# A change to a kernel

A Trainium2 kernel in raw Bass. Each change is traced through the code before it is run; then its result is given, and at the end why.

## The inputs

From the reference program:

~~~python
D_MODEL = 1024
BATCH = 1
SEQ = 512
DEPTH = 2
GRID_W = 64
CTX_LEN = 256
HEAD_DIM = 64
N_HEADS_A = 8
N_KV_A = 2
N_HEADS_B = 8
N_KV_B = 2
BRANCH_WIDTH = 512
CONV_K = 3
WINDOW = 128
Q_BLOCK = 128
N_BRANCH = 3
N_EXPERTS = 16
EXPERT_HIDDEN = 1024
CAPACITY_FACTOR = 2
ROPE_BASE = 10000.0
EPS = 1e-6
NEG_INF = -1e30
KV_A = N_KV_A * HEAD_DIM
KV_B = N_KV_B * HEAD_DIM
KV_END = 2 * KV_A + 2 * KV_B
OFF_QA = KV_END
OFF_QB = OFF_QA + N_HEADS_A * HEAD_DIM
OFF_CONV = OFF_QB + N_HEADS_B * HEAD_DIM
OFF_GATE = OFF_CONV + 3 * BRANCH_WIDTH
PROJ_WIDTH = OFF_GATE + N_BRANCH * D_MODEL
DEPTH_2 = 1
A_HEADS = D_MODEL // (2 * HEAD_DIM)
A_KV_HEADS = max(1, A_HEADS // 4)
A_WINDOW = 128
B_HEADS = D_MODEL // (2 * HEAD_DIM)
B_PATTERNS = ((128, 1), (512, 4), (2048, 16))
BLOCK = 128
ROPE_THETA = 10000.0
NEG = -1e30
A_WIDTH = A_HEADS * HEAD_DIM
A_KV_WIDTH = A_KV_HEADS * HEAD_DIM
B_WIDTH = B_HEADS * HEAD_DIM
MIX_WIDTH = A_WIDTH + B_WIDTH
IN_WIDTH = sum(IN_SPLITS)
def setup_inputs(seed=0):
    out = dict(first_inputs(seed))
    for name, value in second_inputs(seed + 1).items():
        if name != "x":
            out[name + "_2"] = value
    return out
def setup_inputs(seed=0):
    import zlib
    import numpy as np
    out = dict(_drawn_inputs(seed))
    spreads = {}
    factors = {'ctx': 3.119,
     'g_mix': 4.549,
     'g_ffn': 5.887,
     'qg_a': 8.0,
     'kg_a': 8.0,
     'qg_b': 8.0,
     'kg_b': 8.0,
     'sink_b': 8.0,
     'norm_gain_2': 2.706,
     'q_norm_a_2': 8.0,
     'k_norm_a_2': 8.0,
     'sinks_a_2': 8.0,
     'q_norm_b_2': 8.0,
     'k_norm_b_2': 8.0}
    for name, (base, spread) in spreads.items():
        noise = np.random.default_rng([zlib.crc32(name.encode()), seed]).standard_normal(out[name].shape)
        drawn = base * np.exp(spread * noise) if base else spread * noise
        out[name] = __import__('jax').numpy.asarray(drawn.astype(out[name].dtype))
    for name, factor in factors.items():
        out[name] = (out[name] * factor).astype(out[name].dtype)
    return out
~~~

## The kernel

This version passes the check below. Parts that the changes do not touch are left out, as marked.

~~~python
from contextlib import ExitStack
import numpy as np
import concourse.bass as bass
from concourse import mybir
F32 = mybir.dt.float32
ALU = mybir.AluOpType
ACT = mybir.ActivationFunctionType
AX = mybir.AxisListType
P = 128
D = 1024
KD = D // P
NX, NC = 512, 256
# ... lines 13 to 24 left out
RING = 6
MORE = 13
# ... lines 27 to 75 left out
        self.sem, self.at = sem, {k: n + 1 for n, k in enumerate(keys)}
        assert len(self.at) == len(keys)
def program(nc, x, c, ctx_in, c_ctx, w_ada, b_ada, g_mix, g_ffn, w_in, qg_a, kg_a, qg_b, kg_b, sink_b, conv_w,
            w_branch, w_out, w_router, w_e_gate, w_e_up, w_e_down, norm_gain_2, w_in_2, q_norm_a_2, k_norm_a_2,
            sinks_a_2, q_norm_b_2, k_norm_b_2, w_out_2, consts, out):
    with ExitStack() as stack:
        def sb(name, shape):
            return stack.enter_context(nc.sbuf_tensor(name, shape, F32))
        def sem(name):
            return stack.enter_context(nc.semaphore(name))
# ... lines 86 to 93 left out
        vbuf = sb("vbuf", [P, 2560])
# ... lines 95 to 176 left out
        weight_sums = [four(b) for b in (kbuf[:, D:D + 512], vbuf[:, 2 * D:2 * D + 512], pr[:].rearrange("p k t -> p (k t)")[:, D:D + 512])]
# ... lines 178 to 218 left out
        w_full = [sem(f"weights_landed{i}") for i in range(RING + MORE)]
        full = [sem(f"psum_full{i}") for i in range(5)]
        free = [sem(f"psum_free{i}") for i in range(5)]
        act_step, dve_step = sem("act_step"), sem("dve_step")
# ... lines 223 to 328 left out
        def with_modulation(l, jobs):
            if l > 0:
                return jobs
            def long(j):
                return {"hsum": 0, "wsum": 0, "gate2": 2}.get(j[0], 1)
# ... lines 334 to 338 left out
            for j in jobs:
# ... lines 340 to 343 left out
                if j[0] == "wsum" or j[0] == "branch" and j[3] % 2:
# ... lines 345 to 379 left out
        def plan_layer(l):
# ... lines 381 to 386 left out
            dense = conv + [("hsum", l), ("wsum",) + pairs[0]]
            for at, (_, br, n) in enumerate(pairs):
                dense += [("gate2", l, br, n), ("branch", l, br, 2 * n)]
                dense += [("wsum",) + p for p in pairs[at + 1:at + 2]] + [("branch", l, br, 2 * n + 1)]
# ... lines 391 to 395 left out
        def plan_second():
            first = list(RAW) + [("v", 2, 0)] + [("qk", 2, f"qa{j}") for j in range(2, 4)]
            first += [("qk", 2, f"kb{j}") for j in range(4)] + [("qk", 2, f"qb{j}") for j in range(4)]
            first += [("v", 2, 1), ("v", 2, 2)] + [("silg", 2, d) for d in range(4)]
            return pipelined(2, first) + attention_order(2) + [("wt", 2, m, t) for m in range(4) for t in range(NX // P)]
        SEVEN = ("p1", "p6", "p5", "p7", "p2", "p4", "p3")
        PLAN = {0: plan_layer(0), 1: plan_layer(1), 2: plan_second()}
        PH = [(0, "mix"), (1, "mix"), (2, "mix")]
        STREAMS = [(0, "x"), (0, "c"), (1, "x")]
        FIRST = [("adf", 0, 1, q) for q in range(4)] + [("ns", 0), ("adft", 0, 1)]
        FIRST += [("adf", 0, 0, q) for q in range(4)] + [("adft", 0, 0), ("pv", 1)]
        every = FIRST + [j for n in range(3) for j in PLAN[n]]
        def of(*kinds):
            return [j for j in every if j[0] in kinds]
        def event(name, keys):
            return Count(sem(name), keys)
        sq_ready = event("square_ready", [("n", 0, "mix", d) for d in range(KD)] + of("lg") + [("n", 2, "mix", d) for d in range(KD)])
        part_squares = event("part_squares_ready", [(d, a) for h in range(2) for a in (0, NX) for d in range(4 * h, 4 * h + 4)])
        part_added = event("part_squares_added", [0, NX])
        factor_ready = event("token_factor_diag", [1])
        xw_ready = event("mixed_in", of("wout"))
        rw_ready, diag_ready = event("router_scaled", of("rb")), event("router_bias_diag", of("rb"))
        acc_ready = event("squares_added", STREAMS)
        square_added = event("square_added", list(range(1, KD - 1)))
        lgT_ready = event("logits_copied", STREAMS)
        rtok_ready = event("token_scale_ready", STREAMS)
        h_parts = [ph + (d, a) for ph in PH if ph[1] == "mix" for a in ((0, 512) if ph[0] < 2 else (0,)) for d in range(KD)]
        hpre = event("h_scaled", h_parts)
        h_ready = event("h_ready", h_parts)
        amp_ready = event("amplitude_ready", [(0, 0), (2, 0), (0, 1), (1, 0), (1, 1)])
        raw_scaled = event("raw_scaled", RAW)
        xT_ready, first_added = event("x_turned", list(range(1, KD, 2))), sem("first_squares_added")
        hs_of = {n: [j for j in PLAN[n] if j[0] == "hs"] for n in range(3)}
        rms_ready = event("root_ready", [("norm", 0, "mix")] + hs_of[0] + [("ss", 0, "x"), ("ss", 0, "c"), ("norm", 1, "mix", 0), ("norm", 1, "mix", NX)]
                          + hs_of[1] + [("ss", 1, "x"), ("norm", 2, "mix")] + hs_of[2])
        hs_number = {j: n for m in range(3) for n, j in enumerate(hs_of[m])}
        qsq_ready = event("head_square_ready", of("qk"))
        qn_ready = event("head_normed", of("hs"))
        q_ready = event("head_rotated", of("rot"))
        v_ready = event("values_ready", of("v"))
        cg_ready = event("conv_gate_copied", of("conv_c"))
        cu_used = event("conv_input_used", of("conv_taps"))
        oc_ready = event("conv_ready", of("conv_b"))
        s_ready = event("scores_copied", [j + (a,) for j in of("S") for a in range(2)])
        p_ready = event("exp_ready", [j + (a,) for j in of("E") for a in range(2)])
        sd_ready = event("sink_shifted", of("K"))
        sx_ready = event("sink_exp_ready", of("K"))
        rc_ready = event("row_sum_inverted", of("Q"))
        bank_jobs = [of("T", "R")[r::2] for r in range(2)]
        bank_of = {j: r for r in range(2) for j in bank_jobs[r]}
        tb_full = [event(f"turned_full{r}", bank_jobs[r]) for r in range(2)]
        tb_done = [event(f"turned_copied{r}", bank_jobs[r]) for r in range(2)]
# ... lines 448 to 454 stand in the diff
        pair_sigmoid = event("gate_pair_sigmoid", [j[1:] + (q,) for j in of("gate2") for q in ("11", "22", "21", "12")])
        PAIRS_FIRST = {l: [j for j in PLAN[l] if j[0] == "gate2"][0][1:] for l in range(DEPTH)}
        branch_before, gate_before = {}, {}
        for l in range(DEPTH):
            dense_jobs = [j for j in PLAN[l] if j[0] in ("gate2", "branch")]
            gates_in_order = [j for j in dense_jobs if j[0] == "gate2"]
            gate_before.update({j: i[1:] for i, j in zip(gates_in_order, gates_in_order[1:])})
            branch_before.update({j: dense_jobs[n - 1] for n, j in enumerate(dense_jobs) if j[0] == "gate2" and n})
        LAST_PAIR = {l: [j for j in PLAN[l] if j[0] == "gate2"][-1][1:] for l in range(DEPTH)}
        gate_used = event("gate_used", of("branch", "silg"))
        ada_copied = event("modulation_copied", [j for j in of("adf") if j[3] == 3] + of("rsum"))
        ada_done = event("modulation_ready", of("adft", "adag"))
        acc_used = event("modulation_chunk_used", of("acc"))
        sil_sig = sem("cond_sigmoid")
        sil_ready = sem("cond_ready")
        aff_max, aff_exp = event("router_max", STREAMS), event("router_exp", STREAMS)
        aff_ready = event("router_softmax", STREAMS)
        picked, chosen_ready = event("tokens_picked", STREAMS), event("chosen_ready", STREAMS)
        tok_ready = event("tok_ready", of("tok"))
        LAST_CTX = ("tok", 0, NT // P - 1)
        TILES_OF = {"x": (0, NX // P), "c": (NX // P, NT // P)}
# ... lines 476 to 481 stand in the diff
        xt_ready, out_added = event("x_in_token_order", of("xt")), event("out_added", of("wt"))
        ROUNDS = E // QUAD
        job = {}
        used, parts = [0] * 5, [0] * 5
        turn = [0]
        SIDE_BANK = [3072, 3584]
        HALF_ORDER = [("eg", 0), ("eu", 0), ("eg", 1), ("eu", 1), ("ed", 0), ("ed", 1)]
        def first_pieces(i):
            at = {}
            def put(u, *pieces):
                at.setdefault(u, []).extend(pieces)
            for k in range(4):
                put(9 + k, ("ht", i, k))
            if i + 1 < ROUNDS:
                put(16, ("in", i + 1, 0), ("in", i + 1, 1))
                put(17, ("ht", i, 4), ("ht", i, 5), ("in", i + 1, 2))
                put(18, ("ht", i, 6), ("ht", i, 7), ("in", i + 1, 3))
                for d in range(4, KD):
                    put(16 + d, ("in", i + 1, d))
            else:
                for n, u in enumerate((12, 13, 14, 17)):
                    put(u, ("back", i, 2 * n), ("back", i, 2 * n + 1))
                for n, u in enumerate((18, 19)):
                    put(u, ("backc", i, 2 * n), ("backc", i, 2 * n + 1))
                put(21, ("out", i, 0), ("out", i, 1))
                put(22, ("out", i, 2), ("out", i, 3))
                put(23, ("outc", i, 0), ("outc", i, 1))
            return at
        AHEAD = 3
        FIRST_STEPS = [("piece", ("in", 0, 0)), ("piece", ("in", 0, 1))]
        for u in range(AHEAD):
            for part in range(2):
                FIRST_STEPS.append(("product", 0, "eg", 0, u, part))
                if u == 0 and part == 0:
                    FIRST_STEPS.append(("piece", ("chosen", 0, "c")))
                FIRST_STEPS.append(("piece", ("in", 0, 2 * u + 2 + part)))
        FIRST_STEPS += [("piece", ("inc", 0, m)) for m in range(2)]
        for u in range(AHEAD):
            FIRST_STEPS.append(("product", 0, "eg", 0, u, "c"))
            if u + 2 < 4:
                FIRST_STEPS.append(("piece", ("inc", 0, u + 2)))
        for i in range(ROUNDS):
            for u in range(AHEAD if i == 0 else 0, 4 * len(HALF_ORDER)):
                pieces = first_pieces(i).get(u, [])
                by_pair = i + 1 == ROUNDS and HALF_ORDER[u // 4] == ("ed", 0)
                if by_pair and u % 4 == 0:
                    for kk in range(4):
                        FIRST_STEPS.append(("product", i, "ed", 0, kk, 0))
                        if kk in (1, 2):
                            FIRST_STEPS += [("piece", ("ht", i, 2 * kk + 2 + n)) for n in range(2)]
                for n, part in enumerate((1, "c") if by_pair else (0, 1, "c")):
                    FIRST_STEPS.append(("product", i) + HALF_ORDER[u // 4] + (u % 4, part))
# ... lines 534 to 596 left out
        LOOPC = {}
# ... lines 598 to 604 left out
        chunk_at = []
        chunk_end = []
        chunk_key = {}
# ... lines 608 to 617 left out
        def add_chunk(key, dmas, s=None):
# ... lines 619 to 626 left out
            chunk_at.append((s, landed[s]))
            chunk_end.append(None)
            chunk_key[key] = n
        def cols(w, lo, n):
            return w[:, lo:lo + n].rearrange("(k p) f -> p k f", p=P)
        def ring3(s, k=8):
            return ring[:, s, :].rearrange("p (k f) -> p k f", k=k)
# ... lines 634 to 676 left out
        def chunk_of(j):
            kind, l, t = j[0], j[1], j[2]
            if kind == "qk":
                n = int(t[2:] or 0)
                if t[0] == "k" and l < 2:
                    return ("kv", l, "ab".index(t[1])), 0
                if l < 2:
                    return (t[:2], l, n // 2), n % 2
                return ("k2a", 0) if t == "ka" else ({"qa": "q2a", "kb": "k2b", "qb": "q2b"}[t[:2]], n // 2), n % 2
            if kind == "v":
                return ((("kv", l, t), 1) if l < 2 else (("k2a", 0), 1) if t == 0 else (("v2b", t - 1), 0))
            if kind[:4] == "conv":
                return (kind, l, t // 2), t % 2
            if kind in ("gate2", "wsum"):
                return ("gate", l, t, j[3]), 0
            if kind == "branch":
                return ("branch", l, t, j[3] // 2), j[3] % 2
            if kind == "side":
                return chunk_of((t, l, j[3]))
            if kind == "wt":
                return ("wout2", t), 0
            if kind == "silg":
                return ("g2a" if t < 4 else "g2b", t % 4 // 2), t % 2
            return ("wout", l, t // 2), t % 2
        def chunk_dmas(key):
# ... lines 702 to 724 left out
            if name == "gate":
                return plain(wi, OFF_GATE + key[2] * D + n * CH)
            return plain(w_out[l], n * CH)
        WEIGHTED = ("qk", "v", "conv_c", "conv_x", "conv_b", "gate2", "wsum", "branch", "silg", "side", "wout", "wt")
        def chunk_keys(j):
            if j[0] in ("adf", "acc"):
                return [j]
            return [chunk_of(j)[0]] if j[0] in WEIGHTED else []
        for n, jobs in enumerate((FIRST + PLAN[0], PLAN[1], PLAN[2])):
            for j in jobs:
                if j == ("hsum", 0):
# ... lines 736 to 739 left out
                for key in chunk_keys(j):
                    if key not in chunk_key:
# ... lines 742 to 818 left out
        o_number = {j[1:]: n for n, j in enumerate(of("O"))}
        of_pair = {}
        for j in of("T"):
            of_pair.setdefault(j[1:3], []).append(j)
        @block.tensor
        def _(pe):
# ... lines 825 to 866 left out
            def weights(key):
                n = chunk_key[key]
                slot, value = chunk_at[n]
                pe.wait_ge(w_full[slot], value)
                return n, slot
            def need(ev, key):
                pe.wait_ge(ev.sem, ev.at[key])
            seen_h = set()
            def product(key, ph, lhs, rhs, w, nk):
# ... lines 876 to 878 left out
                for a, e in halves(w):
                    for k in range(nk):
                        if key in RAW:
                            rhs = m3
                        elif ph is not None and (ph, k, a) not in seen_h:
                            need(h_ready, ph + (k, a))
                            seen_h.add((ph, k, a))
                        mm = pe.matmul(ps[:, b + a:b + e], lhs[:, k, :], rhs[:, k, a:e], start=k == 0, stop=k == nk - 1)
                part(mm, key)
            def seven_products(j):
                l = j[1]
                half = (NT, NX)[l] // 2
                cn, slot = weights(chunk_of(j)[0])
                if j[1:] == PAIRS_FIRST[l]:
                    need(oT_ready, ("O", l, 2 * TILES[l] - 1))
                    need(token_sums_ready, ("hsum", l))
# ... lines 895 to 898 left out
                w = ring3(slot)
                s1, s2, s4 = weight_sums
                t1, t2, t4 = token_sums[l]
                def times(name, bank, lhs, rhs, first):
# ... lines 903 to 905 left out
                    mm.then_inc(seven_full.sem, 1)
                times("p1", a, w[:, 0:4, 0:P], h3[:, 0:4, 0:half], True)
                need(weight_sums_ready, ("wsum",) + j[1:])
                times("p6", b, s2, t2, True)
                times("p5", c, s1, t1, True)
# ... lines 911 to 917 left out
                times("p3", c, s4, h3[:, 4:8, half:2 * half], False)
                chunk_end[cn] = (seven_full.sem, seven_full.at[j[1:] + ("p3",)])
            def run(j):
                kind, l = j[0], j[1]
                if kind == "side":
                    w, m, a, q = j[2:]
                    key = (w, l, m) + ((a,) if l < 2 else ())
                    cn, slot = weights(chunk_of(j)[0])
# ... lines 926 to 930 left out
                    for k in range(per * q, per * (q + 1)):
                        mm = pe.matmul(ps[:, BANK[SIDE]:BANK[SIDE] + hi - lo], ring3(slot)[:, k, m % 2 * P:(m % 2 + 1) * P],
# ... lines 933 to 946 left out
                elif kind == "wt":
# ... lines 948 to 950 left out
                    cn, slot = weights(chunk_of(j)[0])
                    b = begin(j)
                    for k in range(KD):
                        mm = pe.matmul(ps[:, b:b + CH], o2[:, k, t * P:(t + 1) * P], ring3(slot)[:, k, :],
# ... lines 955 to 957 left out
                elif kind in ("conv_c", "conv_x", "hsum", "wsum") or kind == "silg" and j in job:
                    pass
                elif kind == "gate2":
                    seven_products(j)
                elif kind in ("qk", "conv_b", "silg", "branch", "wout"):
                    ck, m = chunk_of(j)
                    cn, slot = weights(ck)
                    w = ring3(slot)[:, :, m * P:(m + 1) * P]
# ... lines 966 to 984 left out
                elif kind == "v":
                    ck, m = chunk_of(j)
# ... lines 987 to 989 left out
                    for t in range(nt):
                        for k in range(KD):
                            mm = pe.matmul(ps[:, b + t * n:b + (t + 1) * n], h3[:, k, t * P:(t + 1) * P],
                                           ring3(slot)[:, k, m * P:m * P + n], start=k == 0, stop=k == KD - 1)
                    part(mm, j)
                    chunk_end[cn] = (full[job[j][0]], job[j][2])
                elif kind == "adf":
# ... lines 997 to 1002 left out
                    for k in range(2):
                        for r in range(4):
                            mm = pe.matmul(ps[32 * r:32 * (r + 1), b:b + CH], silc[:, 2 * q + k, :],
                                           ring3(slot, 2)[:, k, r * CH:(r + 1) * CH],
# ... lines 1007 to 1027 left out
                elif kind == "acc":
                    chunk_end[chunk_key[j]] = (acc_used.sem, acc_used.at[j])
# ... lines 1030 to 1180 left out
            def experts_first():
# ... lines 1182 to 1247 left out
                for step in FIRST_STEPS:
# ... lines 1249 to 1262 left out
                    if i + 1 == ROUNDS and w == "ed":
                        chunk = [first_chunk(i, w, half, kk, pair) for pair in range(2)]
                        slot_of = [chunk_at[n][0] for n in chunk]
                        if sub != "c":
                            pe.wait_ge(w_full[slot_of[sub]], chunk_at[chunk[sub]][1])
# ... lines 1268 to 1279 left out
                    else:
                        chunk = [first_chunk(i, w, half, k) for k in two]
                        slot_of = [chunk_at[n][0] for n in chunk]
                        if sub != "c":
# ... lines 1284 to 1288 left out
                            pe.wait_ge(w_full[slot_of[sub]], chunk_at[chunk[sub]][1])
# ... lines 1290 to 1320 left out
            def experts_second():
# ... lines 1322 to 1360 left out
                def first_raw(d):
# ... lines 1362 to 1364 left out
                    cn, slot = weights(chunk_of(RAW[0])[0])
                    need(hpre, (2, "mix", d, 0))
                    b = BANK[job[RAW[0]][0]]
                    mm = pe.matmul(ps[:, b:b + NX], ring3(slot)[:, d, 0:P], m3[:, d, 0:NX], start=d == 0, stop=d == KD - 1)
# ... lines 1369 to 1376 left out
                for step in PAIR_STEPS:
# ... lines 1378 to 1387 left out
                    slot, value = chunk_at[n]
                    pe.wait_ge(w_full[slot], value)
# ... lines 1390 to 1417 left out
            for l in range(DEPTH):
                for j in PLAN[l]:
# ... lines 1420 to 1423 left out
            for j in PLAN[2][1:]:
                run(j)
        @block.sync
        def _(sp):
            def load(n):
                slot = chunk_at[n][0]
                if chunk_prev[n] is not None:
                    done, value = chunk_end[chunk_prev[n]]
                    sp.wait_ge(done, value)
                for since, place in after_sums:
                    if n >= since and slot == place and (chunk_prev[n] is None or chunk_prev[n] < since):
                        sp.wait_ge(seven_full.sem, seven_full.at[LAST_PAIR[0] + ("p3",)])
                if n - LOOPC[0] in FIRST_PLACES:
                    done, value = chunk_end[LOOPC[0] - 1]
                    sp.wait_ge(done, value)
# ... lines 1439 to 1453 left out
                for at, src in chunks[n]:
                    if len(at) == 2:
                        dst = expert_dst(at[0], slot, at[1])
                    else:
                        rows, k, ks, cs = at
                        dst = ring3(slot, k)[rows, ks, cs]
                    sp.dma_start(dst, src).then_inc(w_full[slot], 16)
# ... lines 1461 to 1476 left out
            write_rows(0, "x", 2, 4)
            load(LOOPC[0] + 4)
            load(LOOPC[0] + 5)
            write_rows(0, "c", 4, 6)
            for r in FIRST_PLACES:
                load(LOOPC[0] + r)
            end = LOOPC[0] + RING + len(FIRST_PLACES)
            for n in range(end, LOOPC[1] + EARLY):
                load(n)
            later = ONCE_AT.index(23)
            for r in ONCE_AT[:later] + ONCE_AT[later + 1:]:
                load(LOOPC[1] + r)
            for n in range(LOOPC[1] + EARLY, len(chunks)):
                if second_first.get(MIDDLE - 1) == n:
                    load(LOOPC[1] + ONCE_AT[later])
                if second_first.get(MIDDLE) == n:
                    write_rows(1, "x", 0, 4)
                if n - LOOPC[1] not in ONCE_AT:
                    load(n)
            for j in of("wt"):
                m, t = j[2:]
                sp.wait_ge(out_added.sem, out_added.at[j])
                sp.dma_start(out[0, t * P:(t + 1) * P, m * CH:(m + 1) * CH], xtok[t][:, m, :]).then_inc(s_out, 16)
            sp.wait_ge(s_out, 16 * len(of("wt")))
        @block.gpsimd
        def _(pool):
            phases = [0]
            def meet():
                phases[0] += 1
                pool.sem_inc(s_phase, 1)
                pool.wait_ge(s_phase, 4 * phases[0])
            def fetch_rows(l, i, groups):
                for g in groups:
                    m = 2 * i + g if g < 2 else 8 + i
                    pool.indirect_dma_start(gathered[l][g], None, rows[l, "xxc"[g]],
                                            bass.IndirectOffsetOnAxis(idx[:, m:m + 1], 0)).then_inc(rows_landed[l, "xxc"[g]], 16)
            def add_rows(i):
                if i == 0:
                    pool.wait_ge(s_zeroed, 16 * NT // P)
                for pair in range(2):
                    pool.wait_ge(first_out.sem, first_out.at[i, pair])
                    for e in range(2):
                        n = QUAD * i + 2 * pair + e
                        own = slice(e * CX, (e + 1) * CX)
                        pool.indirect_dma_start(sums["x"], bass.IndirectOffsetOnAxis(slots[0:CX, 0, n:n + 1], 0),
                                                ye[own, pair, :], None, compute_op=ALU.add).then_inc(s_summed["x"], 16)
                        pool.indirect_dma_start(half_rows, bass.IndirectOffsetOnAxis(slots[0:2 * CC, 1, n:n + 1], 0),
                                                ye[own, 2, pair * 512:(pair + 1) * 512], None,
                                                compute_op=ALU.add).then_inc(s_summed["c"], 16)
                        pool.wait_ge(s_summed["x"], 16 * (n + 1))
                        pool.wait_ge(s_summed["c"], 16 * (n + 1))
            def bring_back():
# ... lines 1529 to 1534 stand in the diff
            pool.wait_ge(s_clear, 1)
            pool.wait_ge(q_ready.sem, q_ready.at["rot", 0, "ka"])
            for t in range(NT // P):
# ... lines 1538 to 1543 stand in the diff
                    pool.dma_start(con[:, C_MASK:C_MASK + 6 * P], consts[:, C_MASK2:C_COS2]).then_inc(s_rope2, 16)
                    meet()
                pool.wait_ge(rows_written[l, "x"], 64)
                pool.wait_ge(chosen_ready.sem, chosen_ready.at[l, "x"])
                fetch_rows(l, 0, (0, 1))
                if l == 0:
                    pool.wait_ge(rows_written[0, "c"], 32)
                    pool.wait_ge(chosen_ready.sem, chosen_ready.at[0, "c"])
                    fetch_rows(0, 0, (2,))
                    pool.wait_ge(first_full.sem, first_full.at["inc", 0, 3])
                    fetch_rows(0, 1, (0, 1, 2))
                    for i in range(2, ROUNDS):
                        pool.wait_ge(first_full.sem, first_full.at["in", i - 1, KD - 1])
                        fetch_rows(0, i, (0, 1, 2))
                        add_rows(i - 2)
                    add_rows(ROUNDS - 2)
                    bring_back()
                    pool.dma_start(wr[:, :, :], w_router[1].rearrange("(k p) e -> p k e", p=P)).then_inc(s_router, 16)
                else:
                    for i in range(1, ROUNDS):
                        pool.wait_ge(piece_full.sem, piece_full.at["in", i - 1, KD - 1])
                        fetch_rows(1, i, (0, 1))
        class Engine:
            def __init__(self, eng, step_sem):
                self.eng, self.step, self.n, self.phases = eng, step_sem, 0, 0
            def do(self, ins, ev=None, key=None):
                if ev is None:
                    self.n += 1
                    ins.then_inc(self.step, 1)
                    self.eng.wait_ge(self.step, self.n)
                else:
                    ins.then_inc(ev.sem, 1)
                    self.eng.wait_ge(ev.sem, ev.at[key])
            def need(self, ev, key):
                self.eng.wait_ge(ev.sem, ev.at[key])
            def read(self, key):
                slot, _, value = job[key]
                self.eng.wait_ge(full[slot], value)
                return BANK[slot]
            def release(self, key):
                self.eng.sem_inc(free[job[key][0]], 1)
            def meet(self):
                self.phases += 1
                self.eng.sem_inc(s_phase, 1)
                self.eng.wait_ge(s_phase, 4 * self.phases)
        @block.scalar
        def _(act):
            A = Engine(act, act_step)
            sc = nc.scalar
            def func(o, i, f, **kw):
                return sc.activation(o, i, f, **kw)
            load_params(act, 0)
# ... lines 1596 to 1636 left out
            def run(j):
# ... lines 1638 to 1714 left out
                elif kind == "gate2":
                    half = (NT, NX)[l] // 2
                    b = BANK[job[j][0]]
                    if j[1:] != PAIRS_FIRST[l]:
                        A.need(gate_used, branch_before[j])
                    A.need(seven_full, j[1:] + ("p1",))
                    A.do(sc.copy(probT[:, 1, 0:half], ps[:, b:b + half]), first_product, j[1:])
                    A.need(seven_full, j[1:] + ("p2",))
# ... lines 1723 to 1891 left out
            for l in range(DEPTH):
                norm((l, "mix"), NT, halves(NT)[0:2 - l])
                for j in PLAN[l]:
# ... lines 1895 to 1899 left out
            for j in PLAN[2]:
                run(j)
        @block.vector
        def _(dve):
# ... lines 1904 to 1926 left out
            def add_square(d):
                V.need(sq_ready, ("n", 0, "mix", d))
                return v.tensor_tensor(h3[:, 0, :], h3[:, 0, :], h3[:, d, :], ALU.add)
# ... lines 1930 to 1937 left out
            def accumulate(j):
                l, g, q = j[1:]
                slot, value = chunk_at[chunk_key[j]]
                dve.wait_ge(w_full[slot], value)
# ... lines 1942 to 1944 left out
                for k in range(2):
                    weight = ring3(slot, 2)[:, k, :]
                    for w in range(2):
# ... lines 1948 to 1950 left out
                        else:
                            ins = v.scalar_tensor_tensor(macc[n % 2][w], weight, s, macc[n % 2][w], ALU.mult, ALU.add)
# ... lines 1953 to 1956 left out
            def modulation_group(j):
# ... lines 1958 to 1960 left out
                for w in range(2):
                    ins = v.tensor_tensor(mod3[:, l, 8 * g:8 * (g + 1), w].rearrange("p (r h) -> p r h", h=2),
                                          ps[:, b + 8 * w:b + 8 * (w + 1)].rearrange("p (h r) -> p r h", h=2), bias, ALU.add)
# ... lines 1964 to 1968 left out
                for m, (sc_, gain_at) in enumerate(((SC1, PG_MIX), (SC2, PG_FFN))):
                    if 8 * g == sc_:
                        gain = pv[:, l, gain_at:gain_at + KD].unsqueeze(2).broadcast_to([P, KD, 2])
                        V.do(v.scalar_tensor_tensor(amp4[:, l, m], mod3[:, l, sc_:sc_ + KD, :], 1.0, gain, ALU.add, ALU.mult))
                        V.do(v.tensor_scalar(amp4[:, l, m], amp4[:, l, m], D ** 0.5, None, ALU.mult), amp_ready, (l, m))
            def modulation_first(j):
                g = j[2]
                b = V.read(j)
                for h in range(2):
                    bias = pv[:, 0, PB_ADA + 8 * g + h:PB_ADA + 8 * (g + 1):2].unsqueeze(2).broadcast_to([P, 4, 2])
                    ins = v.tensor_tensor(mod3[:, 0, 8 * g + h:8 * (g + 1):2, :],
                                          ps[:, b + 8 * h:b + 8 * (h + 1)].rearrange("p (r w) -> p r w", w=2), bias, ALU.add)
# ... lines 1981 to 1985 left out
                if g == 1:
                    gain = pv[:, 0, PG_MIX:PG_MIX + KD].unsqueeze(2).broadcast_to([P, KD, 2])
                    V.do(v.scalar_tensor_tensor(amp4[:, 0, 0], mod3[:, 0, SC1:SC1 + KD, :], 1.0, gain, ALU.add, ALU.mult))
# ... lines 1989 to 1992 left out
            def run(j):
# ... lines 1994 to 2014 left out
                elif kind == "pv":
                    params(1)
                    V.do(v.tensor_reduce(of_group[:, :], ident.rearrange("p (g e) -> p g e", e=E), AX.X, ALU.add))
                    V.do(v.tensor_reduce(of_expert[:, :], ident.rearrange("p (g e) -> p e g", e=E), AX.X, ALU.add))
# ... lines 2019 to 2026 left out
                        V.need(qsq_ready, j)
                        V.do(v.tensor_copy(qk_dest(*j[1:])[:, 0:w], ps[:, b:b + w]))
                    V.release(j)
                    if j == RAW[0]:
                        for d in range(KD):
                            V.do(v.tensor_tensor(h3[:, d, 0:NX], m3[:, d, 0:NX], rsn, ALU.mult), h_ready, (2, "mix", d, 0))
                elif kind == "hs":
                    V.need(rms_ready, j)
                    root = roots[hs_number[j] % 2]
                    V.do(v.reciprocal(root[:, 0:w], root[:, 0:w]))
                    t = qk_dest(*j[1:])[:, 0:w]
                    V.do(v.scalar_tensor_tensor(t, t, gain_col(*j[1:]), root[:, 0:w], ALU.mult, ALU.mult), qn_ready, j)
                elif kind == "rot":
                    t = qk_dest(*j[1:])[:, 0:NX]
                    if j[1:] == (0, "ka"):
                        dve.wait_ge(s_const, 16)
                    b = V.read(j)
                    V.do(v.tensor_tensor(turn_term, ps[:, b:b + NX], con[:, C_SIN:C_SIN + NX], ALU.mult))
                    V.release(j)
                    V.do(v.tensor_tensor(t, t, con[:, C_COS:C_COS + NX], ALU.mult))
                    V.do(v.tensor_tensor(t, t, turn_term, ALU.add), q_ready, j)
                elif kind == "conv_x":
                    m, half = j[2:]
                    a, e = ((0, 512), (512, NT))[half]
                    u, y = conv_u, q3[:, m]
                    tap = [pv[:, l, PCONV + 4 * t + m:PCONV + 4 * t + m + 1] for t in range(3)]
                    if (l, m, half) == (0, 0, 0):
                        dve.wait_ge(s_zeroed, 16 * NT // P)
                    V.need(cg_ready, ("conv_c", l, m, half))
                    b = V.read(j)
                    V.do(v.tensor_tensor(u[:, a:e], u[:, a:e], ps[:, b:b + e - a], ALU.mult))
                    V.release(j)
                    V.do(v.tensor_scalar(y[:, a:e], u[:, a:e], tap[1], None, ALU.mult))
                elif kind == "conv_taps":
                    m, half = j[2:]
                    a, e = ((0, 512), (512, NT))[half]
                    u, y = conv_u, q3[:, m]
                    tap = [pv[:, l, PCONV + 4 * t + m:PCONV + 4 * t + m + 1] for t in range(3)]
                    V.do(v.scalar_tensor_tensor(y[:, a + 1:e], u[:, a:e - 1], tap[0], y[:, a + 1:e], ALU.mult, ALU.add))
                    V.do(v.scalar_tensor_tensor(y[:, a:e - 1], u[:, a + 1:e], tap[2], y[:, a:e - 1], ALU.mult, ALU.add), cu_used, j)
                elif kind == "conv_b":
                    y = q3[:, j[2]]
                    b = V.read(j)
                    V.do(v.tensor_tensor(y[:, 0:w], y[:, 0:w], ps[:, b:b + w], ALU.mult), oc_ready, j)
                    V.release(j)
                elif kind == "hsum":
                    half = (NT, NX)[l] // 2
                    b11, b12 = h3[:, 0:4, 0:half], h3[:, 0:4, half:2 * half]
                    b21, b22 = h3[:, 4:8, 0:half], h3[:, 4:8, half:2 * half]
                    t1, t2, t4 = token_sums[l]
                    V.do(v.tensor_tensor(t1, b12, b11, ALU.subtract))
                    V.do(v.tensor_tensor(t2, b22, t1, ALU.subtract))
# ... lines 2079 to 2097 stand in the diff
                    second, third = ps[:, b:b + half], ps[:, c:c + half]
                    p1, c12, c22 = probT[:, 1, 0:half], probT[:, 0, half:2 * half], probT[:, 1, half:2 * half]
                    V.need(first_product, j[1:])
                    V.need(seven_full, j[1:] + ("p6",))
                    V.do(v.tensor_tensor(c12, p1, second, ALU.add), seven_added, j[1:] + ("u2",))
                    V.need(seven_full, j[1:] + ("p7",))
                    V.do(v.tensor_tensor(c22, p1, second, ALU.add), seven_added, j[1:] + ("u3",))
                    V.do(v.tensor_tensor(c22, c22, third, ALU.add), seven_added, j[1:] + ("22",))
                    V.need(seven_full, j[1:] + ("p4",))
                    V.do(v.tensor_tensor(p1, p1, second, ALU.add), seven_added, j[1:] + ("21",))
                    V.need(pair_sigmoid, j[1:] + ("11",))
                    V.release(j)
                    V.need(seven_full, j[1:] + ("p3",))
                    V.do(v.tensor_tensor(c12, c12, third, ALU.add), seven_added, j[1:] + ("12",))
                    V.release(j + ("c",))
                elif kind == "branch":
                    br, d = j[2], j[3]
                    g = probT[:, d % 2, 0:w]
                    V.need(pair_sigmoid, (l, br, d // 2, "12"))
                    b = V.read(j)
                    if br == 2:
                        V.do(v.tensor_tensor(m3[:, d, 0:w], g, ps[:, b:b + w], ALU.mult), gate_used, j)
                        V.release(j)
                    else:
                        V.do(v.tensor_tensor(g, g, ps[:, b:b + w], ALU.mult))
                        V.release(j)
                        V.do(v.tensor_tensor(m3[:, d, 0:w], m3[:, d, 0:w], g, ALU.add), gate_used, j)
                elif kind == "silg":
                    d = j[2]
                    g = rs[:, 0:w] if d >= 4 else probT[:, d % 2, 0:w]
                    V.need(sig_ready, j)
                    b = V.read(j)
                    V.do(v.scalar_tensor_tensor(sg2[:, d, :], g, 1.0, ps[:, b:b + w], ALU.add, ALU.mult), gate_used, j)
                    V.release(j)
                elif kind == "rb":
                    dve.wait_ge(s_router, 16 * (l + 1))
                    for n in range(2):
                        ins = v.tensor_tensor(wrs[:, n], wr[:, :, :], amp4[:, l, 1, :, n].unsqueeze(2).broadcast_to([P, KD, E]), ALU.mult)
                        if n:
                            V.do(ins, rw_ready, j)
                        else:
                            V.do(ins)
                    b = V.read(j)
                    V.do(v.tensor_copy(bcol, ps[0:E, b:b + 2]))
                    V.release(j)
                    V.do(v.tensor_scalar(diag[:, 0, :], ident[0:E, 0:E], bcol[:, 0:1], None, ALU.mult))
                    V.do(v.tensor_scalar(diag[:, 1, :], ident[0:E, 0:E], bcol[:, 1:2], None, ALU.mult), diag_ready, j)
                elif kind == "rr":
                    b = V.read(j)
                    for n, (t0, t1) in enumerate(((0, 4), (4, 6))):
                        V.do(v.tensor_copy(brep[:, t0:t1, :],
                                           ps[:, b + n * E:b + (n + 1) * E].unsqueeze(1).broadcast_to([P, t1 - t0, E])))
                    V.release(j)
                elif kind == "lg" and j[2]:
# ... lines 2152 to 2155 left out
                    ins = v.tensor_tensor(total, total, square_of(l, d)[:, a:e], ALU.add)
# ... lines 2157 to 2162 left out
                elif kind == "wout":
# ... lines 2164 to 2166 left out
                    V.do(v.scalar_tensor_tensor(xT[:, d, a:e], ps[:, b:b + e - a], mod3[:, l, GT1 + d, a // 512:a // 512 + 1],
                                                xT[:, d, a:e], ALU.mult, ALU.add), xw_ready, j)
# ... lines 2169 to 2187 left out
                elif kind == "wt":
# ... lines 2189 to 2192 left out
                    V.do(v.tensor_tensor(xtok[t][:, m, :], xtok[t][:, m, :], ps[:, b:b + CH], ALU.add), out_added, j)
                    V.release(j)
                elif kind == "S":
# ... lines 2196 to 2201 left out
                    for a in range(2):
# ... lines 2203 to 2209 left out
                        V.do(v.tensor_tensor_reduce(scored(j[1], j[2], a, u), ps[:, b + u["lo"]:b + u["hi"]], mask, -SCALE, least,
                                                    ALU.add, ALU.min, stats(nms, t, u, a)), s_ready, j + (a,))
                        V.release(j + (a,))
                    if j[2] % 4 == 3 and (l, u["br"]) in SINK:
                        sink = by_pair(sinks[:, SINK[l, u["br"]], :])
                        V.do(v.tensor_tensor(sinkd[:, t % 2, :].rearrange("p (g a) -> p g a", a=2), sink,
                                             nms[:, t % 2, :].rearrange("p (g a) -> p g a", a=2), ALU.add), sd_ready, ("K", j[1], t))
                elif kind == "Q":
                    t = j[2]
                    V.need(p_ready, ("E", l, 4 * t + 3, 1))
                    if (l, t // TILES[l]) in SINK:
                        V.need(sx_ready, ("K", l, t))
                        V.do(v.tensor_tensor(lsum[:, t % 2, :], lsum[:, t % 2, :], sinke[:, t % 2, :], ALU.add))
# ... lines 2223 to 2282 left out
            def choose(l, st, b):
# ... lines 2284 to 2291 left out
                elif l == 0:
                    for h in range(2):
                        r = slice(h * CC, (h + 1) * CC)
                        V.do(v.tensor_scalar(slots[r, 1, :], ps[r, b:b + E], 2.0, float(h), ALU.mult, ALU.add))
# ... lines 2296 to 2301 left out
            def affinities(j):
# ... lines 2303 to 2309 left out
                V.do(v.tensor_tensor(gates, gates, brep[:, t0:t1, :], ALU.add))
                V.do(v.tensor_reduce(mxn[:, t0:t1], gates, AX.X, ALU.max))
                V.do(v.tensor_tensor(gates, gates, of_token(mxn), ALU.subtract), aff_max, j[1:])
                V.need(aff_exp, j[1:])
                V.do(v.tensor_reduce(sdif[:, t0:t1], gates, AX.X, ALU.add))
# ... lines 2315 to 2319 left out
            def experts_first():
                def added(p):
# ... lines 2322 to 2324 left out
                    if kind in ("out", "back"):
                        V.do(v.scalar_tensor_tensor(xT[:, n, 0:NX], ps[:, b:b + NX], mod3[:, 0, GT2 + n, 0:1], xT[:, n, 0:NX],
                                                    ALU.mult, ALU.add), first_added_out, p)
                        return
                    for d in (2 * n, 2 * n + 1):
                        o = b + d % 2 * NC
                        ins = v.scalar_tensor_tensor(xT[:, d, NX:NT], ps[:, o:o + NC], mod3[:, 0, GT2 + d, 1:2], xT[:, d, NX:NT],
                                                     ALU.mult, ALU.add)
# ... lines 2333 to 2349 left out
                for i in range(ROUNDS):
# ... lines 2351 to 2355 left out
                    if i + 1 == ROUNDS:
                        for d in range(6):
                            added(("back", i, d))
                    hidden(i, 1, "eu")
                last = ROUNDS - 1
                for p in [("back", last, d) for d in (6, 7)] + [("backc", last, n) for n in range(4)]:
                    added(p)
                def add_part(d, a):
                    e = NX if a == 0 else NT
                    dve.wait_ge(part_squares.sem, part_squares.at[d, a])
                    ins = v.tensor_tensor(h3[:, 0, a:e], h3[:, 0, a:e], h3[:, d, a:e], ALU.add)
# ... lines 2367 to 2370 left out
                for p in [("out", last, d) for d in range(4)] + [("outc", last, n) for n in range(2)]:
                    added(p)
# ... lines 2373 to 2375 left out
                for d in range(4, KD):
                    added(("out", last, d))
# ... lines 2378 to 2380 left out
                added(("outc", last, 2))
# ... lines 2382 to 2385 left out
                added(("outc", last, 3))
# ... lines 2387 to 2392 left out
            def experts_second():
                def added(i, d, *pair):
# ... lines 2395 to 2397 left out
                    V.do(v.scalar_tensor_tensor(xT[:, d, 0:NX], ps[:, b:b + NX], mod3[:, 1, GT2 + d, 0:1], xT[:, d, 0:NX],
                                                ALU.mult, ALU.add), pair_added, p)
# ... lines 2400 to 2411 left out
                for i in range(ROUNDS):
                    outs = list(range(KD)) if i > 0 else []
                    for d in outs[0:3]:
                        added(i - 1, d)
                    hidden(i, 0, "eg")
                    for d in outs[3:4]:
                        added(i - 1, d)
                    for d in outs[4:7]:
                        added(i - 1, d)
                    hidden(i, 0, "eu")
                    for d in outs[7:]:
                        added(i - 1, d)
# ... lines 2424 to 2426 left out
                for pair in range(2):
                    for d in range(KD):
                        added(ROUNDS - 1, d, pair)
            for j in FIRST:
                run(j)
            for l in range(DEPTH):
                for j in PLAN[l]:
# ... lines 2434 to 2440 left out
            for j in PLAN[2]:
# ... lines 2442 to 2457 left out
~~~

## The check

Each version is built for the chip and then run in the instruction-level simulator with its race detector on. The run must end, and the outputs must be finite and agree with the reference within bounds. A version can fail by a data race, a semaphore race, a deadlock, NaN or inf, wrong values, a read of memory that it has not written, or a refusal by the build. The simulator fills memory that was never written with NaN and refuses most reads of bytes that still belong to an earlier tile. The race detector takes semaphore waits and drains, with what follows from them, as order. Queue order serves between TensorE's matmuls and transposes, except in the row-tile case below; on another engine it does not order a compute instruction's write after an earlier compute instruction's read, whatever the distance. It also counts as data races, when nothing orders them, two engines on one PSUM bank and 32-partition quadrant, reads included; two matmuls from different row tiles of one tiling mode into one bank and quadrant; and two Pool instructions in which different Q7 cores both read or both write the same 16 partitions, the cores being counted from each operand's start partition. A wait on an engine's compute instruction covers its earlier compute instructions. Most reads of SBUF or PSUM bytes last written under another tensor's name are refused, padding included.

## Change 1, to the kernel above

~~~diff
--- before.py
+++ after.py
@@ -448,7 +448,7 @@
         pv_done = event("values_summed", of("V"))
         oT_ready = event("outT_ready", of("O"))
         sig_ready = event("gate_sigmoid", of("silg"))
-        token_sums_ready, weight_sums_ready = event("token_sums_ready", of("hsum")), event("weight_sums_ready", of("wsum"))
+        token_sums_ready, weight_sums_ready = event("token_sums_ready", of("hsum")), event("weight_sums_ready", [k for j in of("wsum") for k in (j + (1,), j)])
         seven_full = event("seven_products_full", [j[1:] + (p,) for j in of("gate2") for p in SEVEN])
         first_product = event("first_product_copied", [j[1:] for j in of("gate2")])
         seven_added = event("seven_products_added", [j[1:] + (q,) for j in of("gate2") for q in ("u2", "u3", "22", "21", "12")])
@@ -476,6 +476,7 @@
         SPAN = {"x": (0, NX), "c": (NX, NT)}
         rows_written = {(l, st): sem(f"rows_written{l}{st}") for l, st in STREAMS}
         rows_landed = {(l, st): sem(f"rows_landed{l}{st}") for l, st in STREAMS}
+        s_pool_sum = sem("weight_sums_begun")
         s_clear, s_zeroed = sem("zero_rows_set"), sem("expert_sums_zeroed")
         s_summed = {st: sem(f"expert_outputs_summed_{st}") for st in ("x", "c")}
         s_back = sem("expert_sums_back")
@@ -1529,6 +1530,24 @@
                 for t in range(NT // P):
                     st, r = ("x", t * P) if t < NX // P else ("c", t * P - NX)
                     pool.dma_start(back[t], sums[st][r:r + P, :]).then_inc(s_back, 16)
+            def weight_sum(j):
+                slot, value = chunk_at[chunk_key[chunk_of(j)[0]]]
+                pool.wait_ge(w_full[slot], value)
+                if ("gate2",) + j[1:] in gate_before:
+                    pool.wait_ge(seven_full.sem, seven_full.at[gate_before[("gate2",) + j[1:]] + ("p3",)])
+                else:
+                    pool.wait_ge(token_sums_ready.sem, token_sums_ready.at["hsum", j[1]])
+                a = ring3(slot)
+                a11, a12, a21, a22 = a[:, 0:4, 0:P], a[:, 4:8, 0:P], a[:, 0:4, P:2 * P], a[:, 4:8, P:2 * P]
+                s1, s2, s4 = weight_sums
+                added[0] += 2
+                pool.tensor_tensor(s1, a21, a22, ALU.add).then_inc(s_pool_sum, 1)
+                pool.wait_ge(s_pool_sum, added[0] - 1)
+                pool.tensor_tensor(s2, s1, a11, ALU.subtract).then_inc(s_pool_sum, 1)
+                pool.wait_ge(s_pool_sum, added[0])
+                pool.tensor_tensor(s4, a12, s2, ALU.subtract).then_inc(weight_sums_ready.sem, 1)
+                pool.tensor_tensor(a21, a11, a21, ALU.subtract).then_inc(weight_sums_ready.sem, 1)
+            added = [0]
             load_params(pool, 1)
             pool.memset(clear, 0.0).then_inc(s_clear, 1)
             pool.dma_start(wr[:, :, :], w_router[0].rearrange("(k p) e -> p k e", p=P)).then_inc(s_router, 16)
@@ -1538,6 +1557,9 @@
                 st, r = ("x", t * P) if t < NX // P else ("c", t * P - NX)
                 pool.dma_start(sums[st][r:r + P, :], clear).then_inc(s_zeroed, 16)
             for l in range(DEPTH):
+                for j in PLAN[l]:
+                    if j[0] == "wsum":
+                        weight_sum(j)
                 if l == 1:
                     pool.wait_ge(oT_ready.sem, oT_ready.at["O", 1, 2 * TILES[1] - 1])
                     pool.dma_start(con[:, C_COS:C_HELD], consts[:, C_COS2:C_END]).then_inc(s_rope2, 16)
@@ -2079,19 +2101,6 @@
                     for k in range(4):
                         V.do(v.tensor_tensor(t4[k], b21[:, k, :], t2[:, k, :], ALU.subtract))
                     V.do(v.tensor_tensor(b12, b22, b12, ALU.subtract), token_sums_ready, j)
-                elif kind == "wsum":
-                    slot, value = chunk_at[chunk_key[chunk_of(j)[0]]]
-                    dve.wait_ge(w_full[slot], value)
-                    gate = ("gate2",) + j[1:]
-                    if gate in branch_before:
-                        V.need(seven_full, gate_before[gate] + ("p3",))
-                    a = ring3(slot)
-                    a11, a12, a21, a22 = a[:, 0:4, 0:P], a[:, 4:8, 0:P], a[:, 0:4, P:2 * P], a[:, 4:8, P:2 * P]
-                    s1, s2, s4 = weight_sums
-                    V.do(v.tensor_tensor(s1, a21, a22, ALU.add))
-                    V.do(v.tensor_tensor(s2, s1, a11, ALU.subtract))
-                    V.do(v.tensor_tensor(s4, a12, s2, ALU.subtract))
-                    V.do(v.tensor_tensor(a21, a11, a21, ALU.subtract), weight_sums_ready, j)
                 elif kind == "gate2":
                     half = (NT, NX)[l] // 2
                     b, c = BANK[job[j][0]] + 512, BANK[job[j + ("c",)][0]]
~~~

### Trace

1. Hunks in order.
 - `weight_sums_ready` gets two keys per wsum, `j + (1,)` then `j`, instead of one.
 - A new semaphore `s_pool_sum`.
 - A Pool function `weight_sum`. It reads a ring slot, writes `s1, s2, s4` (pieces of `kbuf`, `vbuf`, `pr`) and writes a21 of the slot. It waits on `w_full`, `seven_full`, `token_sums_ready` and `s_pool_sum`.
 - A loop at the head of Pool's `for l` runs it for every wsum of `PLAN[l]`.
 - The Vector branch `elif kind == "wsum"` is removed. With it go its `w_full` wait, its `seven_full` wait and four `V.do`.

2. Counts on `weight_sums_ready`. `Count` gives key n the value n+1. The first wsum has (1,) at 1 and `j` at 2, the second 3 and 4, and wsum n has `j` at 2n+2. PE's `need(weight_sums_ready, ("wsum",) + j[1:])` uses the plain key, so it waits for 2, 4, ..., 2n+2. Pool adds one on the `s4` instruction and one on the a21 instruction, two per trip. PE therefore passes only when both have completed, whichever finishes first. Could the next trip's increment fill in for a missing one? The next trip waits for the previous pair's p3, and PE issues that p3 after its own wait for both. No.

3. Counts on `s_pool_sum`. Trip 0: `added[0]` becomes 2, s1 raises the semaphore to 1, the wait is for 1, s2 raises it to 2, the wait is for 2. Trip 1: 4, waits for 3 and 4. The list is never reset between layers, and neither is the semaphore. Only Pool increments it, with one increment outstanding at each wait. `added = [0]` is assigned after the `def` but before the first call, and the closure mutates the list element, so no name is unbound.

4. Hazards inside one trip. The Trainium skill's GPSIMD page warns that consecutive Pool instructions are not a barrier between the Q7 cores.
 - s2 reads s1, after `pool.wait_ge(s_pool_sum, added[0] - 1)`.
 - s4 reads s2, after the wait for `added[0]`.
 - a21 is written after s1's read of a21, and that read finished before the first wait.
 - s4 and a21 run with no wait between them. s4 reads a12 and s2 and writes s4; the last instruction reads a11 and a21 and writes a21. No byte written by one is touched by the other.
 - Every operand spans all partitions from 0, so each core keeps its own 16 partitions and the two-core rule is not met.

5. Hazards across trips. The second pair's trip overwrites s1, s2 and s4, which PE reads for the first pair. `gate_before` maps each gate but the first of a layer to the preceding pair, so Pool waits for that pair's `("p3",)`. `times("p3", c, s4, ...)` is the last product printed, and a wait on a PE instruction covers the earlier ones, including p6 and p5. Pool's own unwaited read of s2 by the previous s4 is covered as well: it finished before PE could pass 2n+2, and p3 came later. The middle and last pairs repeat this pattern.

6. The first trip of a layer. Its gate is not in `gate_before`, so Pool takes the else arm and waits for `token_sums_ready.at["hsum", j[1]]`. That key exists, since the event is over `of("hsum")` with jobs `("hsum", l)`. Does it order Pool after the earlier users of `kbuf`, `vbuf` and `pr`? The old first wsum had no wait except `w_full`, because the old test `gate in branch_before` also fails for n = 0. It was ordered by Vector's place after hsum: `[("hsum", l), ("wsum",) + pairs[0]]`. The increment of `token_sums_ready` is on hsum's last instruction, so Pool inherits all that Vector had done and waited for up to there. Only what Vector might learn between hsum and wsum would be lost. `with_modulation` may insert jobs there in layer 0, in left-out lines. hsum has length 0 in `long`, and the printed insertion test names wsum and branch. Nothing printed shows a dependence hanging on that gap.

7. The ring slot. Pool waits `w_full[slot]` for the chunk's value, the same pair that PE uses. Can the slot be reloaded before a late Pool reads it? `chunk_end[cn]` is `seven_full` at this pair's p3, and p3 follows PE's wait on Pool's sums. So SP's reload comes after Pool's reads and its a21 write. PE's only product before that wait is p1, which reads `w[:, 0:4, 0:P]`, that is a11, and Pool only reads a11. The products that may use a21 stand after the `need`.

8. Later writers of `kbuf`, `vbuf` and `pr`. Pool's writes precede the PE wait, PE's p3 follows, and Vector's gate2 waits on `("p3",)` of the same pair. Vector is therefore ordered after Pool without the removed code. The removed `seven_full` wait gave Vector only a p3 that the preceding gate2 had already waited for. The removed `w_full` wait guarded only that branch's reads and its a21 write.

9. Deadlock in layer 0. Before the loop Pool waits for `q_ready` of `"rot", 0, "ka"`, early in PLAN[0], and issues the zeroing DMAs that conv needs through `s_zeroed`. It then blocks in weight sums. The later Pool work in layer 0 begins with the `rows_written` and `chosen_ready` waits and `fetch_rows`, used by `experts_first`. These follow the dense part: the choice needs the router logits, which follow wout. Does anything in PLAN[0] need Pool's later steps? `wr` and the layer-1 parameters are issued before the loop. Nothing printed closes a cycle.

10. Deadlock in layer 1. Pool enters these sums after layer 0's `add_rows`, `bring_back` and the `wr` DMA. Those need `experts_first` results, which come before PLAN[1] on the other engines. Afterwards come the `oT_ready` wait, the two `con` loads on `s_rope2` and `meet()`. The loads are now later than before; they hold the second set of tables, for PLAN[2]. `meet()` needs four arrivals. If another engine met between attention and the last gate pair, PE would wait for Pool's sums while Pool's arrival came after them. The other engines' `meet` calls are left out. The Pool code places it before `fetch_rows(1, ...)`, which fits a meeting before `experts_second`, but this stays open.

11. Operands. All are F32 SBUF views `[P, 4, 128]`; none is in PSUM, which Pool cannot reach. `tensor_tensor` is an ordinary Pool operation. The formulas match the removed ones term for term, and a21 is updated in place at identical addresses. The tensor names are unchanged, so no foreign-name read arises.

12. Fall-through. Vector's `run` with kind "wsum" now matches no printed branch. Other kinds such as `conv_c` have no printed Vector branch either, though lines 1994 to 2014 and the chain's end are left out. One further semaphore is added; the full count cannot be formed.

13. Weighing. No printed line gives a race or a miscount. The riskiest access is Pool's first write of `s1` into `kbuf` in each layer, closed by the `token_sums_ready` wait on hsum's final Vector instruction. Reuse is closed by the p3 wait. The remaining doubts are the unseen `meet` positions and jobs between hsum and wsum. The forecast is a pass.

Verdict before the run: it passes the check (chance of passing: 80 in 100).

### Result

The version passed the check. It also gave the right result on a Trainium2 chip.

## Why change 1 passed

A near version failed with a data race:

~~~text
RaceCondition: Single-core race (core 0)
WRITE(vbuf) without proper synchronization with prior op READ(vbuf) which is DVE instruction #414, but this WRITE is only synchronized with DVE instructions through #413.
[cut]
~~~

From that version to this one:

~~~diff
--- before.py
+++ after.py
@@ -1536,4 +1536,6 @@
                 if ("gate2",) + j[1:] in gate_before:
                     pool.wait_ge(seven_full.sem, seven_full.at[gate_before[("gate2",) + j[1:]] + ("p3",)])
+                else:
+                    pool.wait_ge(token_sums_ready.sem, token_sums_ready.at["hsum", j[1]])
                 a = ring3(slot)
                 a11, a12, a21, a22 = a[:, 0:4, 0:P], a[:, 4:8, 0:P], a[:, 0:4, P:2 * P], a[:, 4:8, P:2 * P]
~~~

The weakest place is the first weight sum of a layer. In the kernel before, the Vector engine ran `("wsum",) + pairs[0]` after `("hsum", l)`, and each `V.do` waited for its own completion. That protected the scratch pieces of `kbuf`, `vbuf` and `pr` against Vector's own earlier accesses without a semaphore between engines. On Pool that order is gone, and the first gate pair has no entry in `gate_before`, so no `("p3",)` wait applies.

The `else` arm restores it: Pool waits for `token_sums_ready.at["hsum", j[1]]`, raised by hsum's last instruction. It thereby follows all Vector work up to there.

The near version differs only by this arm. Its message has a WRITE of `vbuf` that is synchronized with DVE through #413, while the read is #414. `weight_sums[1]`, unpacked as `s2`, lies in `vbuf`, so the write is likely Pool's first `s2`. The message names neither the writing engine nor what #414 is, and the placement of `token_sums` is left out. The rule, from the check and the message: a write on another engine needs a semaphore wait that covers the earlier read.

Later pairs wait for the preceding pair's p3, which follows PE's uses of the sums. Inside a trip, waits on `s_pool_sum` order s1, s2 and s4. The GPSIMD page asks for such a wait where a Pool instruction reads partitions that a different core wrote; by step 4 each core here keeps its own partitions.

The trace in hindsight. Step 6 decided it: it asked what orders Pool after earlier users of the buffers and closed on the hsum wait, the arm whose absence fails in the near version. Step 13 singled out the write of `s1` into `kbuf`; the near version's message names `vbuf`, where `s2` lies, covered by the same wait. The recount holds: 2n+2 per wsum, and waits for 1, 2, then 3, 4.

Steps 6, 9, 10 and 12 rested partly on left-out lines: jobs between hsum and wsum, the other engines' `meet` calls, the fall-through of Vector's `run`, the semaphore count. Step 4's claim that all operands span the partitions from 0 also relied on the left-out `four`. The pass settles these for the simulator, and the right result on a chip was reported separately.

To carry over. When a block moves from one engine to another, check its first trip per loop for order that came from the old engine's own waits, and find the semaphore wait that now covers earlier reads of the scratch it overwrites.
